# A change to a kernel

A Trainium2 kernel in Tile. Each change is traced through the code before it is run; then its result is given, and at the end why.

## The inputs

From the reference program:

~~~python
D_MODEL = 1024
BATCH = 1
SEQ = 256
DEPTH = 2
HEAD_DIM = 64
H_GDN = (3 * D_MODEL) // (8 * HEAD_DIM)
H_MOBA = D_MODEL // (4 * HEAD_DIM)
H_MLSTM = D_MODEL // HEAD_DIM - H_GDN - H_MOBA
W_GDN = H_GDN * HEAD_DIM
W_MOBA = H_MOBA * HEAD_DIM
W_MLSTM = H_MLSTM * HEAD_DIM
MIX_WIDTH = W_GDN + W_MOBA + W_MLSTM
CONV_WIDTH = 4
GDN_CHUNK = 64
MLSTM_CHUNK = 64
MOBA_BLOCK = 256
MOBA_TOPK = 3
MOBA_Q_BLOCK = 128
D_FF = 2816
N_SUB = 3
ALPHA = (2 * DEPTH) ** 0.25
BETA_INIT = (8 * DEPTH) ** -0.25
ADA_INIT = 0.1
LN_EPS = 1e-5
NORM_EPS = 1e-6
IN_SIZES = [3 * W_GDN, H_GDN, H_GDN, W_GDN,
            3 * W_MOBA,
            2 * W_MLSTM, W_MLSTM, H_MLSTM, H_MLSTM, W_MLSTM]
IN_SPLITS = [int(s) for s in np.cumsum(IN_SIZES)[:-1]]
D_IN = int(sum(IN_SIZES))
N_MEM = 256
DA_HEADS = 4
DA_HEAD_DIM = 64
DA_V_DIM = 2 * DA_HEAD_DIM
DA_WIDTH = DA_HEADS * DA_V_DIM
HG_HEADS = 4
HG_DK = 128
HG_DV = 128
HG_WIDTH = HG_HEADS * HG_DV
HG_CHUNK = 64
HG_MIN_FORGET = 1e-20
def setup_inputs(seed=0):
    out = dict(first_inputs(seed))
    for name, value in second_inputs(seed + 1).items():
        if name != "x":
            out[name + "_2"] = value
    return out
def setup_inputs(seed=0):
    import zlib
    import numpy as np
    out = dict(_drawn_inputs(seed))
    spreads = {}
    factors = {'gdn_norm': 25.454,
     'mlstm_i_bias': 64.0,
     'mlstm_norm': 7.145,
     'da_lambda_2': 3.352,
     'da_norm_g_2': 21.668,
     'hg_lb_fwd_2': 8.0,
     'hg_lb_bwd_2': 23.265,
     'hg_norm_g_2': 29.475,
     'conv_b_2': 6.688,
     'mem_2': 2.938,
     'w_mem_kv_2': 2.975}
    for name, (base, spread) in spreads.items():
        noise = np.random.default_rng([zlib.crc32(name.encode()), seed]).standard_normal(out[name].shape)
        drawn = base * np.exp(spread * noise) if base else spread * noise
        out[name] = __import__('jax').numpy.asarray(drawn.astype(out[name].dtype))
    for name, factor in factors.items():
        out[name] = (out[name] * factor).astype(out[name].dtype)
    return out
~~~

## The kernel

This version passes the check below. Parts that the changes do not touch are left out, as marked.

~~~python
import itertools
import math
from contextlib import ExitStack, nullcontext
import numpy as np
import concourse.bass as bass
import concourse.tile as tile
from concourse import mybir
F32 = mybir.dt.float32
F32R = mybir.dt.float32r
U8 = mybir.dt.uint8
AF = mybir.ActivationFunctionType
ALU = mybir.AluOpType
AX = mybir.AxisListType
PSUM = bass.MemoryType.PSUM
P = 128
D = 1024
S = 256
KT = D // P
DFF = 2816
NG = DFF // 256
CH = 2048
GW = 384 + 24
ALPHA = 4 ** 0.25
LN_EPS = 1e-5
NORM_EPS = 1e-6
# ... lines 26 to 30 left out
def _small(i):
    out = []
    for l in range(2):
# ... lines 34 to 39 left out
        out.append((f"gnorm{l}", _fcols(np.tile(i["gdn_norm"][l], 2))))
# ... lines 41 to 96 left out
def _win1(w):
# ... lines 98 to 102 left out
    first = np.ascontiguousarray(_chunks_cols(w[:, gates], GW)[0].reshape(P, 2, -1).transpose(1, 0, 2))
# ... lines 104 to 106 left out
    last = _chunks_cols(t[:, n:n + P], P)[0]
# ... lines 108 to 126 left out
ADA = [i + j for i in range(8) for j in (0, 8)] + list(range(16, 24))
# ... lines 128 to 130 left out
def _win2(w):
    c = lambda n, t, m=1: np.arange(n * 512 + t * P, n * 512 + (t + m) * P)
    ff, fb, q, hi, hg, dq, dk, dv, mx = 4, 5, 3, 6, 7, 0, 1, 2, 8
# ... lines 134 to 188 left out
    for _ in weaver(tasks, width):
        pass
class Chunk:
    def __init__(self, net, n, ring):
        self.net, self.raw, self.half, self.ring, self.parts = net, [], n // 2, ring, []
    def hi(self, late=False):
        t, m = self.ring.parts.tile([P, CH // 2], F32R, tag="hi", name="hi"), self.half
        self.net.pin(self.net.nc.scalar.copy(t[:, :m], self.raw[len(self.parts)]), late)
        self.parts.append((t,))
    def lo(self, late=False):
        i, m = [len(p) for p in self.parts].index(1), self.half
        (h,) = self.parts[i]
        t = self.ring.parts.tile([P, CH // 2], F32R, tag="lo", name="lo")
        self.net.pin(self.net.nc.vector.tensor_tensor(out=t[:, :m], in0=self.raw[i], in1=h[:, :m].bitcast(F32), op=ALU.subtract), late)
        self.parts[i] = (h, t)
    def split(self):
        self.hi()
        self.lo()
# ... lines 207 to 209 left out
class Down:
    def __init__(self, net, y, n):
        self.net, self.y, self.n, self.i = net, y, n, 0
        self.kept = []
    def add(self, c, hh, hl):
        i, n = self.i, self.n
        self.i += 1
        self.kept.append((i, c, hh, hl))
# ... lines 218 to 220 left out
        elif i == n - 1:
# ... lines 222 to 226 left out
    def part(self, t, columns):
        mm = self.net.nc.tensor.matmul
        for i, c, hh, hl in self.kept:
            for kk in range(2):
                h, l = (x[kk][:, t * P:(t + 1) * P] for x in (hh, hl))
                w = [(self.y[2 * t + j], *c(kk * D + j * 512, 512)) for j in columns]
                for y, wh, _ in w:
                    mm(y, h, wh, start=i == 0 and kk == 0, stop=False)
                for y, _, wl in w:
                    mm(y, h, wl, start=False, stop=False)
# ... lines 237 to 248 stand in the diff
    def __init__(self, ctx, tc, a, soff, off):
        self.tc, self.nc, self.a = tc, tc.nc, a
        self.soff, self.off = soff, off
        self.where = {}
        nc = tc.nc
        ent = ctx.enter_context
        self.const = ent(tc.tile_pool(name="const", bufs=1))
        self.ring = Ring(tc, ent, "main", 3, 5)
        self.xp = ent(tc.tile_pool(name="xp", bufs=1))
        self.rp = ent(tc.tile_pool(name="rp", bufs=1))
        self.r = ent(tc.tile_pool(name="xap", bufs=1)).tile([P, 2, D], F32, name="res")
        self.rows_made = []
        self.tmp = ent(tc.tile_pool(name="tmp", bufs=2))
        self.adap = ent(tc.tile_pool(name="adap", bufs=2))
        self.dram = ent(tc.tile_pool(name="kvd", bufs=1, space=bass.MemoryType.DRAM))
        self.kv, self.kv_todo = {}, [(l, n) for l in range(2) for n in range(4)]
# ... lines 265 to 271 stand in the diff
    def load_small(self):
        nc, small, src = self.nc, self.small, self.a["small"]
# ... lines 274 to 286 left out
    def constants(self, pool, j):
        nc = self.nc
        for kind, dt in (("consts", F32), ("masks", U8), ("sels", F32R)):
# ... lines 290 to 297 left out
            else:
                with self.tc.tile_pool(name="mskf", bufs=1) if j == 2 else nullcontext(self.rp) as tmp:
                    f = tmp.tile([P, CH] if j < 2 else [P, n], F32, name="mskf", tag="r")[:m, :n]
# ... lines 301 to 304 left out
    def cs(self, name):
        return self.where[name]
    mk = cs
    def sel(self, f):
        return self.cs("sel")[:, 10 - 2 * f:10 - 2 * f + P]
# ... lines 310 to 316 stand in the diff
        ring = ring or self.ring
        c, t = Chunk(self, n, ring), self.load(src, n, ring)
        c.raw = [t[:, :n // 2], t[:, n // 2:n]]
        return c
    def chunk(self, src, n=CH, ring=None):
        c = self.begin(src, n, ring)
        c.split()
        c.split()
        return c
    def ahead(self, srcs, first, beside):
        self.first = cs = [self.begin(*src) for src in srcs]
        do = [iter((c.hi, c.lo, c.hi, c.lo)) for c in cs]
        for i in first:
            next(do[i])()
        self.todo = {k: [next(do[i]) for i in v] for k, v in beside.items()}
    def between(self, step):
        for do in self.todo.pop(step, ()):
            do(late=True)
    def pin(self, i, late=True):
        if late:
            self.tc.keep_in_program_order(i)
    def mm3(self, out, wh, wl, xh, xl, start, stop):
        mm = self.nc.tensor.matmul
        mm(out, wh, xh, start=start, stop=False)
        mm(out, wl, xh, start=False, stop=False)
        mm(out, wh, xl, start=False, stop=stop)
    def load_c(self, pool):
        nc, a = self.nc, self.a
        self.cb = pool.tile([P, D], F32, name="cb")
        c, one = self.cb[:1], self.temp("sq")[:1, :P]
        nc.sync.dma_start(c, a["c"][0:1, :])
        nc.vector.memset(one, 1.0)
        for j in range(2):
# ... lines 350 to 370 stand in the diff
        b = self.sm(f"ada_b{l}")[:, s * 24:(s + 1) * 24]
        v = nc.vector
        if part == 0:
            v.tensor_tensor(out=acc[:, 0:16], in0=acc[:, 0:16], in1=b[:, 0:16], op=ALU.add)
            v.tensor_scalar(out=acc[:, 8:16], in0=acc[:, 8:16], scalar1=1.0, scalar2=None, op0=ALU.add)
        else:
            f = 1.0 if s == 1 else 0.5
            v.tensor_tensor(out=acc[:, 16:24], in0=acc[:, 16:24], in1=b[:, 16:24], op=ALU.add)
            v.tensor_scalar(out=acc[:, 16:24], in0=acc[:, 16:24], scalar1=1.0, scalar2=f, op0=ALU.add, op1=ALU.mult)
        return acc
    def new_x(self):
        return [self.xp.tile([P, KT, S], F32R, tag=t, name=t) for t in ("xh", "xl")]
    def make_xf(self, f, src, A, B, xh, xl, between=lambda: None):
        nc = self.nc
        t = self.temp("xm")
        to = lambda t: self.pin(nc.scalar.activation(out=t, in_=src[:, f], func=AF.Identity, scale=A[:, f:f + 1], bias=B[:, f:f + 1]))
# ... lines 387 to 389 left out
        self.pin(nc.vector.tensor_tensor(out=xl[:, f], in0=t, in1=xh[:, f].bitcast(F32), op=ALU.subtract))
    def start(self, c1, w, ada):
# ... lines 392 to 394 left out
        r = self.rp.tile([P, KT, S], F32, tag="r", name="r")
        xh, xl = self.new_x()
        with ExitStack() as ctx:
            ring = Ring(self.tc, ctx.enter_context, "s", 4, 6)
# ... lines 399 to 405 stand in the diff
                    nc.sync.dma_start(r[:, f:f + 2].rearrange("p k s -> p (k s)"), a["xT"][:, f * S:(f + 2) * S])
                c = self.begin(w[f], ring=ring)
                mod, b = self.ada_out[0, 0], self.sm("ada_b0")
                pair = mod[:, f:f + 9:8]
                self.pin(v.tensor_tensor(out=pair, in0=pair, in1=b[:, f:f + 9:8], op=ALU.add))
                self.pin(v.tensor_scalar(out=mod[:, 8 + f:9 + f], in0=mod[:, 8 + f:9 + f], scalar1=1.0, scalar2=None, op0=ALU.add))
                c.hi(True)
                def rest():
                    c.lo(True)
                    c.hi(True)
                    c.lo(True)
# ... lines 417 to 423 stand in the diff
        self.pin(self.nc.scalar.copy(hi, src), late)
        self.nc.vector.tensor_tensor(out=lo, in0=src, in1=hi.bitcast(F32), op=ALU.subtract)
    def first_products(self, pw, xh, xl, also=lambda k: None):
        w = lambda i, k: [(pw[i], n, *self.first[i](k * 256 + n * P, P)) for n in range(2)]
        last = len(pw) - 1
        for k in range(KT):
            also(k)
            self.products_k(k, sum((w(i, k) for i in range(last)), []), xh, xl)
            if k < KT // 2:
                self.products_k(k, w(last, k), xh, xl)
        for k in range(KT // 2, KT):
            self.products_k(k, w(last, k), xh, xl)
    def products_k(self, k, w, xh, xl):
# ... lines 437 to 441 left out
        for p, n, wh, wl in w:
            mm(p[:, n * S:(n + 1) * S], wh, xl[:, k], start=False, stop=k == KT - 1 and n == 1)
    def ffn(self, wa, wb, xh, xl, conv, extra, fill, gate, made=()):
        nc = self.nc
# ... lines 446 to 452 stand in the diff
            up = lambda g: [self.chunk(wa[n]) for n in range(max(2 * g, ready), 2 * g + 2) if n < 2 * NG]
            for g in range(NG):
                if g < len(made):
                    pab = made[g]
                elif g == 0:
# ... lines 458 to 460 left out
                else:
                    pab = pab[2:] if g == 1 and not made else []
                    pab += [pwt() for _ in cs]
                    for c, pw in zip(cs, pab[-len(cs):]):
                        for n in range(2):
                            self.gemm_b(pw, c, xh, xl, n)
                cs = up(g + 1)
# ... lines 468 to 475 stand in the diff
                    for n in range(2):
                        self.conv3(conv, h[:, n * S:(n + 1) * S], pab[0][:, n * S:(n + 1) * S], 2 * g + n)
# ... lines 478 to 483 left out
                self.split(h, hh, hl)
                held.append((self.begin(wb[g], ring=ring if g or not made else None), *((t[:, :S], t[:, S:]) for t in (hh, hl))))
                if g >= len(made) // 2 - 1:
                    for c, *_ in held:
                        for _ in range(2):
                            c.hi(bool(made) and g < len(made) or conv is not None and g == 0)
                            c.lo(conv is not None and g == 0)
                extra(g, side)
                if gate is not None and g == NG - 3:
                    gate = self.row(gate, F.tile([P, D], F32, bufs=1, tag="gate", name="gate"))
                if fill and g == 3:
                    mem = self.memory(side, *(F.tile([P, KT, S], F32R, bufs=1, tag=t, name=t) for t in ("memh", "meml")))
# ... lines 496 to 504 stand in the diff
            cs = [(l, n, self.chunk(self.a[f"wkv{l}"][n])) for l, n in self.kv_todo[:k]]
            del self.kv_todo[:k]
            halves = itertools.chain(*(self.kv_chunk(F, l, n, c, *mem, pwt, out) for l, n, c in cs))
            def run(k=None):
                for _ in itertools.islice(halves, k):
                    pass
            return run
        return begin
    def kv_chunk(self, F, l, n, c, mmh, mml, pwt, out):
        pw = pwt()
        for j in range(4):
# ... lines 516 to 518 left out
            else:
                self.gemm_a(pw, c, mmh, mml, 256, ts=(j // 2,), ks=ks)
# ... lines 521 to 527 left out
    def conv3(self, l, out, ps, f):
# ... lines 529 to 531 left out
        nc.scalar.activation(out=out, in_=ps, func=AF.Identity, scale=w[1], bias=self.sm(f"cb{l}")[:, f:f + 1])
        nc.vector.scalar_tensor_tensor(out=out[:, 1:], in0=ps[:, :S - 1], scalar=w[0], in1=out[:, 1:], op0=ALU.mult, op1=ALU.add)
        nc.vector.scalar_tensor_tensor(out=out[:, :S - 1], in0=ps[:, 1:], scalar=w[2], in1=out[:, :S - 1], op0=ALU.mult, op1=ALU.add)
    def table(self, name):
        if self.loaded != name:
            with self.tc.issue_after(self.silu.ins):
                self.tc.keep_in_program_order(self.nc.scalar.preload_act_table_set(name))
        self.loaded = None
    def temp(self, name, dt=F32):
        return self.tmp.tile([P, S], dt, bufs={"sq": 3, "xm": 4}.get(name, 1), tag=name, name=name)
    def row(self, cols, out):
        d = self.dram.tile([1, D], F32, name=f"row{len(self.rows_made)}")
        self.rows_made.append(d)
# ... lines 545 to 547 left out
    def rows(self, j):
        t = self.rp.tile([P, 2 * D], F32, tag="r", name="rows")
        self.nc.sync.dma_start(t, self.a["rows"][j:j + 1, :].partition_broadcast(P))
# ... lines 551 to 570 stand in the diff
            bn = self.stats()
# ... lines 572 to 608 stand in the diff
    def norm(self, y, gate, banks, fill, A, B, first=0, again=None):
        nc = self.nc
        self.normal(y, gate, again)
        self.between(-1)
        xh, xl = self.new_x()
        def each(f, p):
            t = self.temp("xm")
            a, b = A[:, f:f + 1], B[:, f:f + 1]
            nc.scalar.activation(out=xh[:, f], in_=p, func=AF.Identity, scale=a, bias=b)
            if f % 2 == 0:
                nc.vector.tensor_scalar(out=t, in0=p, scalar1=a, scalar2=b, op0=ALU.mult, op1=ALU.add)
            else:
                nc.scalar.activation(out=t, in_=p, func=AF.Identity, scale=a, bias=b)
            nc.vector.tensor_tensor(out=xl[:, f], in0=t, in1=xh[:, f].bitcast(F32), op=ALU.subtract)
            self.between(f)
        self.feature_major(banks, fill, first, each)
        return xh, xl
    def residual(self, rows):
        v = self.nc.vector
        for t in range(2):
            r = self.r[:, t]
            if rows is None:
                self.pin(v.tensor_scalar(out=r, in0=r, scalar1=ALPHA, scalar2=None, op0=ALU.mult))
                continue
            self.pin(v.scalar_tensor_tensor(out=r, in0=r, scalar=ALPHA, in1=rows[0], op0=ALU.mult, op1=ALU.mult))
            self.pin(v.scalar_tensor_tensor(out=r, in0=rows[1], scalar=ALPHA, in1=r, op0=ALU.mult, op1=ALU.add))
# ... lines 635 to 641 left out
    def gemm_b(self, pw, c, xh, xl, n, width=256, ks=range(KT)):
        for k in ks:
            self.mm3(pw[:, n * S:(n + 1) * S], *c(k * width + n * P, P), xh[:, k], xl[:, k], k == 0, k == KT - 1)
    def gemm_a(self, pw, c, xh, xl, width, ts=(0, 1), ks=range(KT)):
# ... lines 646 to 654 left out
    def rsqrt(self, src, scale, eps, last=False):
# ... lines 656 to 666 left out
        hi, lo = (self.temp(k, F32R)[:p, :n] for k in ("s1", "s2"))
# ... lines 668 to 675 left out
    def spread(self, out, sel, parts):
        for i, p in enumerate(parts):
            self.nc.tensor.matmul(out, sel, p, start=i == 0, stop=i == 1)
    def conv_silu(self, ps, taps, nf, f, dst, apart=None):
# ... lines 680 to 682 left out
        nc.scalar.activation(out=t, in_=ps, func=AF.Copy, scale=w(3))
# ... lines 684 to 692 left out
    def mixer1(self, l, xh, xl, extra, keep, gate):
        nc, a = self.nc, self.a
        v, sc, mm = nc.vector, nc.scalar, nc.tensor.matmul
        cs = self.cs
        with ExitStack() as ctx:
            M = ctx.enter_context(self.tc.tile_pool(name="m1", bufs=1, reuse_waits="tile"))
            W = ctx.enter_context(self.tc.tile_pool(name="m1v", bufs=2, reuse_waits="tile"))
            py = lambda: self.psy.tile([P, 512], F32, tag="y", name="py")
# ... lines 701 to 707 stand in the diff
            pg, pw0 = [pwt(), pwt()], pz()
            for k in range(KT):
                wh, wl = (ga, gb)[k // 4](k % 4 * GW, GW)
                for t in range(2):
                    ah, al = xh[:, k, t * P:(t + 1) * P], xl[:, k, t * P:(t + 1) * P]
                    for i, (x, w) in enumerate(((ah, wh), (ah, wl), (al, wh))):
                        mm(pg[t][:, :GW], x, w, start=k == 0 and i == 0, stop=k == KT - 1 and i == 2)
                self.products_k(k, [(pw0, n, *c0(k * 256 + n * P, P)) for n in range(2)], xh, xl)
            self.table("natural_log_exp_and_others")
            G = M.tile([P, 2, 24], F32, tag="G", name="G")
            bias = self.sm(f"gbias{l}")
            for t in range(2):
                v.tensor_tensor(out=G[:, t, 0:18], in0=pg[t][:, 384:402], in1=bias, op=ALU.add)
# ... lines 721 to 731 left out
            sc.activation(out=s0, in_=s0, func=AF.Exp, scale=-1.0)
# ... lines 733 to 741 left out
            gl = M.tile([P, 2, 12], F32, tag="gl", name="gl")
# ... lines 743 to 745 left out
            nb = M.tile([P, 2, 6], F32, tag="nb", name="nb")
# ... lines 747 to 760 left out
            def feature_tile(f, ps):
# ... lines 762 to 766 left out
                elif f < 8:
                    sc.copy(bq[:, f - 6], ps)
                elif f < 10:
                    for j, r in enumerate(HALVES):
                        sc.copy(bk[2 * (f - 8) + j][r], ps[r])
                elif f < 13:
                    self.conv_silu(ps, self.sm(f"gconv{l}"), 9, f - 4, vf[:, f - 10])
                elif f < 16:
                    self.conv_silu(ps, self.sm(f"mconv{l}"), 6, f - 13, mq[:, f - 13])
                elif f < 19:
                    self.conv_silu(ps, self.sm(f"mconv{l}"), 6, f - 13, self.temp("xm"), mk[2 * (f - 16):2 * (f - 16) + 2])
                elif f < 22:
                    sc.activation(out=zo[:, f - 16], in_=ps, func=AF.Tanh, scale=0.5)
                else:
                    t = zo[:, f - 22]
                    sc.activation(out=t, in_=ps, func=AF.Tanh, scale=0.5)
                    v.scalar_tensor_tensor(out=t, in0=t, scalar=1.0, in1=ps, op0=ALU.add, op1=ALU.mult)
            def tiles(n, c):
                if n == 0:
                    pw = pw0
                else:
                    pw = pz() if n == 1 else pwt()
                    for j in range(2):
                        self.gemm_b(pw, c, xh, xl, j)
                        if j == 0:
# ... lines 792 to 798 stand in the diff
                pw = pwt()
                for t in range(2):
                    self.gemm_a(pw, c, xh, xl, 256, ts=(t,))
# ... lines 802 to 810 left out
            def products():
                win = lambda n: (a[f"win{l}"][n],)
                todo = [(tiles, n, win(n)) for n in range(5)] + [(tokens, 12, win(12))]
                todo += [(tiles, n, win(n)) for n in range(5, 12)]
                todo += [(odd, None, (a[f"win_odd{l}"], KT * P))] + [(None, None, (a[f"wout{l}"][0],))]
                cs = [None]
                for i, (do, n, _) in enumerate(todo[:-1]):
                    cs.append(self.chunk(*todo[i + 1][2]))
                    yield from do(n, cs[i])
                cs_out.append(cs[-1])
# ... lines 821 to 823 left out
            def more(n):
                nonlocal done
                for _ in range(n):
# ... lines 827 to 829 left out
            def beside(chain, every):
                for i, _ in enumerate(chain):
                    if i % every == every - 1:
                        more(1)
            upto(1)
            L = M.tile([P, 6, 384], F32, tag="L", name="L")
# ... lines 836 to 844 stand in the diff
                mm(d[:, 256:384], cs("gt"), R[:, 256:384], start=False, stop=True)
                sc.activation(out=L[:, h], in_=d[:, 0:384], func=AF.Exp)
# ... lines 847 to 849 left out
            keep()
            upto(6)
            self.gdn_norm_qk(pss, qk, gk, py)
            for n in range(3):
                more(1)
                for h in (2 * n, 2 * n + 1):
                    self.gdn_scores(h, gk[h], qk[:, 3 + h // 2], L, An, nb, py)
                lw = L[:, 2 * n:2 * n + 2]
                for b in (0, 256):
                    v.tensor_tensor(out=lw[:, :, b:b + P], in0=lw[:, :, b:b + P], in1=cs("le")[:, None, :].to_broadcast([P, 2, P]), op=ALU.mult)
            DT = M.tile([P, 12, P], F32, tag="DT", name="DT")
            D = self.rp.tile([P, 12, P], F32, tag="r", name="D")
            heads = [self.moba_head(h, W, bq[:, h // 2], bk[h], vb, pz, bq[:, h // 2]) for h in range(4)]
            beside(weaver([self.gdn_invert(i0, W, An, D, DT, py) for i0 in (0, 4, 8)] + heads, 5), 2)
            upto(15)
            for f in range(3):
                p = py()
                for b in range(2):
                    nc.tensor.transpose(p[:, b * P:(b + 1) * P], vf[:, f, b * P:(b + 1) * P], cs("ident"))
# ... lines 869 to 877 left out
            early, late = self.new_x(), [M.tile([P, 3, S], F32R, tag=t, name="mhl") for t in ("vf", "gv")]
            upto(27)
            gate = self.row(gate, self.rp.tile([P, CH], F32, tag="r", name="gate")[:, :CH // 2])
# ... lines 881 to 892 left out
            hi, lo = ([e[:, f] for f in OUT1[:5]] + [t[:, f] for f in range(3)] for e, t in zip(early, late))
# ... lines 894 to 903 left out
    def gdn_norm_qk(self, pss, qk, gk, py):
        rs = self.rsqrt(pss[:, :S], 1.0, NORM_EPS)
# ... lines 906 to 925 left out
    def gdn_invert(self, i0, W, An, D, DT, py):
        nc = self.nc
        v, sc, mm = nc.vector, nc.scalar, nc.tensor.matmul
        at = lambda i: An[:, i // 2, (i % 2) * 256:(i % 2) * 256 + P]
        D, DT = D[:, i0:i0 + 4], DT[:, i0:i0 + 4]
# ... lines 931 to 959 left out
    def gdn_finish(self, l, M, W2, An, At, DT, gv, be, qk, py):
        nc = self.nc
        v, sc, mm = nc.vector, nc.scalar, nc.tensor.matmul
# ... lines 963 to 965 left out
        lo, hi = slice(0, 64), slice(64, 128)
# ... lines 967 to 1005 left out
        rs = self.rsqrt(ss[:, :S], 1.0 / 64, NORM_EPS)
# ... lines 1007 to 1015 left out
            nc.tensor.transpose(t[:, b * P:(b + 1) * P], p_sb[:, b * P:(b + 1) * P], self.cs("ident"))
# ... lines 1017 to 1023 left out
    def masked_max(self, out, p, mx):
        for t, (x, y) in enumerate(((0, 128), (128, 384))):
            self.nc.vector.tensor_tensor_reduce(out=out[:, x:y], in0=p[:, x:y], in1=self.cs("neg")[:, 128:] if t == 0 else self.cs("neg"),
                                                scale=1.0, scalar=-3e38, op0=ALU.add, op1=ALU.max, accum_out=mx[:, t:t + 1])
# ... lines 1028 to 1031 left out
    def moba_head(self, h, W, q, k, vb, pz, out):
        nc = self.nc
        v, sc = nc.vector, nc.scalar
# ... lines 1035 to 1041 left out
        for t, (x, y) in enumerate(((0, 128), (128, 384))):
            sc.activation(out=s[:, x:y], in_=s[:, x:y], func=AF.Exp, scale=0.125, bias=mx[:, t:t + 1], accum_out=mx[:, 2 + t:3 + t])
        v.reciprocal(out=mx[:, 2:4], in_=mx[:, 2:4])
        for t, (x, y) in enumerate(((0, 128), (128, 384))):
            sc.activation(out=s[:, x:y], in_=s[:, x:y], func=AF.Copy, scale=mx[:, 2 + t:3 + t])
        yield
        yield from self.probs_out(W, s, h, vb, pz, out)
    def mlstm_sums(self, M, gl, py):
        mm, cs = self.nc.tensor.matmul, self.cs
        lf = gl[:, :, 6:12]
        p = py()
        mm(p[:, 0:6], cs("le"), lf[:, 0], start=True, stop=True)
        mm(p[:, 6:12], cs("ones"), lf[:, 0], start=True, stop=False)
        mm(p[:, 6:12], cs("le"), lf[:, 1], start=False, stop=True)
# ... lines 1056 to 1058 left out
    def mlstm_head(self, h, W, G, gl, nbt, q, k, vc, pz, out):
        nc = self.nc
        v, sc, mm = nc.vector, nc.scalar, nc.tensor.matmul
        cs = self.cs
        lf = gl[:, :, 6:12]
        ip = G[:, :, 12:18]
# ... lines 1065 to 1073 stand in the diff
        mm(d[:, 128:256], cs("ones"), R[:, 0:128], start=False, stop=True)
        e = W.tile([P, 512], F32, bufs=3, tag="U", name="e")[:, :384]
# ... lines 1076 to 1079 left out
        for t, (x, y) in enumerate(((0, 128), (128, 384))):
            sc.activation(out=e[:, x:y], in_=e[:, x:y], func=AF.Exp, bias=mx[:, t:t + 1])
        sc.activation(out=mx[:, 2:4], in_=mx[:, 0:2], func=AF.Exp)
        p = pz()
        self.scores(q, k, p)
        for t, (x, y) in enumerate(((0, 128), (128, 384))):
            v.tensor_tensor_reduce(out=e[:, x:y], in0=p[:, x:y], in1=e[:, x:y], scale=0.125, scalar=0.0, op0=ALU.mult, op1=ALU.add,
                                   accum_out=mx[:, 4 + t:5 + t])
# ... lines 1088 to 1094 left out
    def mlstm_norm(self, l, W2, mq, zo, py):
        nc = self.nc
        v, sc, mm = nc.vector, nc.scalar, nc.tensor.matmul
        cs = self.cs
# ... lines 1099 to 1109 left out
        rs = self.rsqrt(ss[:, :S], 1.0 / 64, NORM_EPS, True)
# ... lines 1111 to 1141 left out
        self.pin(nc.scalar.activation(out=self.sin, in_=ang, func=AF.Sin))
        self.pin(nc.scalar.activation(out=self.cos, in_=k, func=AF.Sin))
    def lower_bounds(self, pool, l):
        nc = self.nc
        v, sc = nc.vector, nc.scalar
# ... lines 1147 to 1169 left out
        self.pin(sc.activation(out=lam[:, 0:2], in_=lam[:, 0:2], func=AF.Exp))
# ... lines 1171 to 1175 left out
    def mixer2(self, l, xh, xl, keep, pool):
        nc, a = self.nc, self.a
        v, sc, mm = nc.vector, nc.scalar, nc.tensor.matmul
        cs = self.cs
        with ExitStack() as ctx:
            M = ctx.enter_context(self.tc.tile_pool(name="m2", bufs=1, reuse_waits="tile"))
            W = ctx.enter_context(self.tc.tile_pool(name="m2v", bufs=2, reuse_waits="tile"))
# ... lines 1183 to 1191 left out
            gate = M.tile([P, 4, S], F32, tag="gate", name="gate")
# ... lines 1193 to 1223 left out
            def hgrn_in(hp, part):
                if part == 0:
                    hpair[hp] = [M.tile([P, 2, 2, S], F32, tag=t, name=t) for t in ("F", "XQ", "XK")]
                    hpair[hp].append(W.tile([P, 2, S], F32, bufs=1, tag="hq", name="hq"))
# ... lines 1228 to 1304 left out
        v, sc, mm = nc.vector, nc.scalar, nc.tensor.matmul
# ... lines 1306 to 1352 left out
    def rms_heads(self, W, o4, gain, scale, py):
        nc = self.nc
        v, sc, mm = nc.vector, nc.scalar, nc.tensor.matmul
# ... lines 1356 to 1360 left out
        rs = self.rsqrt(ss[:, :S], scale, NORM_EPS, True)
# ... lines 1362 to 1380 left out
                nc.tensor.transpose(t[:, b * S + tt * P:b * S + (tt + 1) * P], pr[tt][:, b * P:(b + 1) * P], self.cs("ident"))
# ... lines 1382 to 1388 left out
    def diff_head(self, h, dq, dk, dv, lam, W, pz, dst):
        nc = self.nc
        v, sc, mm = nc.vector, nc.scalar, nc.tensor.matmul
# ... lines 1392 to 1397 left out
        for c, p in enumerate(ps):
# ... lines 1399 to 1402 left out
            for t in range(2):
                sc.activation(out=e[:, t * S:(t + 1) * S], in_=p[:, t * S:(t + 1) * S], func=AF.Exp, scale=0.125, bias=m[:, t:t + 1],
                              accum_out=mx[:, 4 + 2 * c + t:5 + 2 * c + t])
# ... lines 1406 to 1409 left out
        pr = []
# ... lines 1411 to 1418 left out
    def mem_head(self, h, mq, mk, mv, hi, lo, W, pz):
        nc = self.nc
        v, sc, mm = nc.vector, nc.scalar, nc.tensor.matmul
        scale = 128 ** -0.5
# ... lines 1423 to 1430 left out
        for t in range(2):
            sc.activation(out=e[:, t * S:(t + 1) * S], in_=p[:, t * S:(t + 1) * S], func=AF.Exp, scale=scale, bias=mx[:, t:t + 1],
                          accum_out=mx[:, 2 + t:3 + t])
# ... lines 1434 to 1438 left out
        self.split(o[:, :S], hi, lo)
    def dump(self, y, g, b, out):
        nc = self.nc
        self.normal(y, None)
        o = self.rp.tile([P, KT, S], F32, tag="r", name="o")
        def each(f, p):
            if f % 2 == 0:
                nc.scalar.activation(out=o[:, f], in_=p, func=AF.Identity, scale=g[:, f:f + 1], bias=b[:, f:f + 1])
# ... lines 1447 to 1450 left out
def program(tc, a, soff, off):
    nc = tc.nc
    with ExitStack() as ctx:
# ... lines 1454 to 1474 stand in the diff
        win2 = lambda l: [(a[f"win2{l}"][i],) for i in range(3)]
        wup = lambda l: [(a[f"wup{l}"][i],) for i in range(3)]
        ph = ExitStack()
        n.psum(ph, "wwwwyyyy")
        xh, xl, small = n.start(c1, a["w13_00"], ada)
        rows = None
        def rest():
            nc.sync.dma_start(n.r, a["xr"])
# ... lines 1483 to 1495 stand in the diff
            return n.ffn(wa, wb, xh, xl, conv, beside, key in fills, gate, made)
        def keep():
            n.residual(rows)
        for l in range(2):
            for s in range(3):
                last = (l, s) == (1, 2)
                mod = n.ada_out[l, s]
                with ph:
                    if (l, s) != (0, 0):
                        n.psum(ph, "zzzyyyww" if s == 1 else "wwwwyyyy")
# ... lines 1506 to 1512 stand in the diff
                        again = n.rows(5)
                        more = fill(2)
                        n.ahead(win2(0), *TIGHT)
                        xh, xl = n.norm(y, gate, "ywww", more, n.sm("lnig"), n.sm("lnib"), 4, again)
                        rows = n.rows(6)
                    else:
# ... lines 1519 to 1521 left out
                        n.ahead(*((w13(l, 1), *TIGHT) if s == 1 else (win1(l), *GATES) if s == 0 else (w13(1, 0), *ROOM)))
                        xh, xl = n.norm(y, gate, "yyyy" if s == 2 else "yyww", more, *nxt)
                        rows = n.rows(3 * l + s)
                    next(run, None)
                ph = ExitStack()
        first.close()
        c2 = ctx.enter_context(tc.tile_pool(name="c2", bufs=1))
        n.constants(c2, 2)
        for l in range(2):
            with ExitStack() as ph:
                n.psum(ph, "zzzyywww")
                y = n.mixer2(l, xh, xl, keep, c2)
                n.ahead(wup(l), *TIGHT)
                xh, xl = n.norm(y, None, "yyww", no_fill(0), n.sm(f"lnag{l}"), n.sm(f"lnab{l}"))
                rows = n.rows(7 + 2 * l)
            with ExitStack() as ph:
                n.psum(ph, "wwwwyyyy")
                run = ffn(a[f"wup{l}"], a[f"wdn{l}"], l, lambda ring: None, (2 + l, 1))
                y, _, fill = next(run)
# ... lines 1541 to 1561 left out
~~~

## The check

Each version is built for the chip and then run in the instruction-level simulator with its race detector on. The run must end, and the outputs must be finite and agree with the reference within bounds. A version can fail by a data race, a semaphore race, a deadlock, NaN or inf, wrong values, a read of memory that it has not written, or a refusal by the build. The simulator fills memory that was never written with NaN and refuses most reads of bytes that still belong to an earlier tile. Tile gives a tile its slot at its first write; tiles of one tag take their slots in the order in which the code first writes them, while other ready work may be reordered; a deadlock over slots is found when the kernel is built.

## Change 1, to the kernel above

~~~diff
--- before.py
+++ after.py
@@ -237,12 +237,13 @@
                 for y, wh, _ in w:
                     mm(y, l, wh, start=False, stop=i == self.n - 1 and kk == 1)
 ROOM = (0, 0, 1), {-1: (1, 2, 2), 2: (0,), 3: (0, 1), 4: (1,), 7: (2, 2)}
-TIGHT = (0,), {-1: (0, 1, 1), 0: (2,), 1: (2,), 2: (0,), 3: (0, 1), 4: (1,), 7: (2, 2)}
+TIGHT = (0, 0), {-1: (1, 1), 0: (2,), 1: (2,), 2: (0,), 3: (0, 1), 4: (1,), 7: (2, 2)}
 GATES = (0, 0, 1), {-1: (1, 0), 0: (0,), 2: (2,), 3: (2, 1), 4: (1,), 6: (2, 2)}
 def no_fill(k):
     return lambda k=None: None
 class Ring:
-    def __init__(self, tc, enter, name, raw, parts):
+    def __init__(self, tc, enter, name, raw, parts, size=CH):
+        self.size = size
         self.raw = enter(tc.tile_pool(name="raw" + name, bufs=raw, reuse_waits="tile"))
         self.parts = enter(tc.tile_pool(name="hi" + name, bufs=parts, reuse_waits="tile")) if parts else None
 class Net:
@@ -265,7 +266,7 @@
         ns = sum(v[1] for v in soff.values())
         self.small = self.const.tile([P, ns], F32, name="small")
         self.ada_out = {}
-        self.first, self.todo, self.lag, self.loaded = [], {}, 0, None
+        self.first, self.todo, self.loaded = [], {}, None
     def psum(self, ctx, order):
         for n in dict.fromkeys(order):
             setattr(self, "ps" + n, ctx.enter_context(self.tc.tile_pool(name="ps" + n, bufs=order.count(n), space=PSUM, reuse_waits="tile")))
@@ -310,7 +311,8 @@
     def selt(self, f):
         return self.cs("selt")[:, f * P:(f + 1) * P]
     def load(self, src, n=CH, ring=None):
-        t = (ring or self.ring).raw.tile([P, CH], F32, tag="raw", name="raw")
+        ring = ring or self.ring
+        t = ring.raw.tile([P, ring.size], F32, tag="raw", name="raw")
         self.nc.sync.dma_start(t[:, :n], src)
         return t
     def begin(self, src, n=CH, ring=None):
@@ -350,21 +352,19 @@
             p = self.psw.tile([P, 512], F32, tag="w", name="pw")
             nc.tensor.matmul(p, one, c[:, j * 512:(j + 1) * 512], start=True, stop=True)
             nc.scalar.activation(out=self.cb[:, j * 512:(j + 1) * 512], in_=p, func=AF.Silu)
-    def ada_chunk(self, l, n, ring=None, late=False):
-        nc = self.nc
+    def ada_begin(self, l, n, j, ring=None):
         s = n // 12
-        if n % 12 == 0:
+        if n % 12 == 0 and j == 0:
             self.ada_out[l, s] = self.adap.tile([P, 24], F32, tag="ada", bufs=4, name="ada")
+        return l, n, j, self.load(self.a[f"ada{l}"][n][:, j * D:(j + 1) * D], D, ring)
+    def ada_tile(self, l, n, j, t):
+        s = n // 12
+        f = ADA[(n % 12) * 2 + j]
         acc = self.ada_out[l, s]
-        t = self.load(self.a[f"ada{l}"][n], ring=ring)
-        for j in range(2):
-            f = ADA[(n % 12) * 2 + j]
-            pr = self.tc.cur_priority
-            self.tc.cur_priority = pr + self.lag
-            i = nc.vector.tensor_tensor_reduce(out=t[:, j * D:(j + 1) * D], in0=t[:, j * D:(j + 1) * D], in1=self.cb, scale=1.0,
-                                               scalar=0.0, op0=ALU.mult, op1=ALU.add, accum_out=acc[:, f:f + 1])
-            self.tc.cur_priority = pr
-            self.pin(i, late)
+        self.pin(self.nc.vector.tensor_tensor_reduce(out=t[:, :D], in0=t[:, :D], in1=self.cb, scale=1.0, scalar=0.0, op0=ALU.mult,
+                                                     op1=ALU.add, accum_out=acc[:, f:f + 1]))
+        if j == 1 and (n % 12 == 11 or n % 12 == 7 and (l, s) != (0, 0)):
+            self.ada_done(l, s, n % 12 == 11)
     def ada_done(self, l, s, part):
         nc = self.nc
         acc = self.ada_out[l, s]
@@ -399,7 +399,7 @@
             self.load_c(c1)
             pws = [p.tile([P, 512], F32, tag=t, name="pw") for p, t in ((self.psy, "y"), (self.psw, "w")) for _ in range(4)]
             for f in range(KT):
-                ada(1, None, True)
+                ada()
                 if f == 0:
                     next(small)
                 if f % 2 == 0:
@@ -417,7 +417,6 @@
                 self.make_xf(f, r, mod[:, 8:16], mod[:, 0:8], xh, xl, rest)
                 for i in (0, 4):
                     self.products_k(f, [(pws[j], n, *c(j * 256 + n * P, P)) for j in range(i, i + 4) for n in range(2)], xh, xl)
-        self.lag = 150
         self.first = [pws[i:i + 2] for i in range(0, 8, 2)]
         return xh, xl, small
     def split(self, src, hi, lo, late=False):
@@ -446,7 +445,7 @@
         with ExitStack() as ctx:
             F = ctx.enter_context(self.tc.tile_pool(name="ffn", bufs=2, reuse_waits="tile"))
             ring = Ring(self.tc, ctx.enter_context, "2", 1, 4)
-            side = Ring(self.tc, ctx.enter_context, "3", 1, 0)
+            side = Ring(self.tc, ctx.enter_context, "3", 2, 0, CH // 2)
             pwt = lambda: self.psw.tile([P, 512], F32, tag="w", name="pw")
             held = []
             ready = 2 * len(made)
@@ -468,8 +467,10 @@
                 if g == len(made) // 2:
                     y = [self.psy.tile([P, 512], F32, tag="y", name="y") for _ in range(4)]
                     down = Down(self, y, NG)
+                extra(g, side, False)
                 while held and g >= len(made) // 2:
                     down.add(*held.pop(0))
+                extra(g, side, False)
                 h = F.tile([P, 512], F32, tag="h", name="h")
                 if conv is not None:
                     u = F.tile([P, 512], F32, tag="cu", name="cu")
@@ -496,9 +497,11 @@
             down.add(*held.pop())
             yield y, gate, self.filler(mem, F, pwt) if fill else no_fill
     def memory(self, ring, hi, lo):
-        m = self.load(self.a["memT"], ring=ring).rearrange("p (k s) -> p k s", k=KT)
-        for k in range(0, KT, 2):
-            self.split(m[:, k:k + 2], hi[:, k:k + 2], lo[:, k:k + 2], True)
+        n = (ring or self.ring).size // S
+        for h in range(0, KT, n):
+            m = self.load(self.a["memT"][:, h * S:(h + n) * S], n * S, ring).rearrange("p (k s) -> p k s", s=S)
+            for k in range(0, n, 2):
+                self.split(m[:, k:k + 2], hi[:, h + k:h + k + 2], lo[:, h + k:h + k + 2], True)
         return hi, lo
     def filler(self, mem, F, pwt, out=dict(bufs=1, tag="kvo")):
         def begin(k):
@@ -551,20 +554,20 @@
         return t[:, :D], t[:, D:]
     def deviation(self, bn):
         nc = self.nc
-        v = nc.vector
+        v, pin = nc.vector, self.pin
         s = self.adap.tile([P, 8], F32, bufs=2, tag="dev", name="dev")
         mean, var, x, y, rs, nb = (s[:, i:i + 1] for i in range(6))
-        v.bn_aggr(out=s[:, 0:2], in_=bn)
+        pin(v.bn_aggr(out=s[:, 0:2], in_=bn))
         nc.scalar.activation(out=y, in_=var, func=AF.Abs_reciprocal_sqrt, bias=self.cs("eps"))
-        v.tensor_scalar(out=x, in0=var, scalar1=LN_EPS, scalar2=-0.5, op0=ALU.add, op1=ALU.mult)
-        v.scalar_tensor_tensor(out=x, in0=x, scalar=y, in1=y, op0=ALU.mult, op1=ALU.mult)
-        v.scalar_tensor_tensor(out=rs, in0=x, scalar=1.5, in1=y, op0=ALU.add, op1=ALU.mult)
-        v.scalar_tensor_tensor(out=nb, in0=mean, scalar=-1.0, in1=rs, op0=ALU.mult, op1=ALU.mult)
+        pin(v.tensor_scalar(out=x, in0=var, scalar1=LN_EPS, scalar2=-0.5, op0=ALU.add, op1=ALU.mult))
+        pin(v.scalar_tensor_tensor(out=x, in0=x, scalar=y, in1=y, op0=ALU.mult, op1=ALU.mult))
+        pin(v.scalar_tensor_tensor(out=rs, in0=x, scalar=1.5, in1=y, op0=ALU.add, op1=ALU.mult))
+        pin(v.scalar_tensor_tensor(out=nb, in0=mean, scalar=-1.0, in1=rs, op0=ALU.mult, op1=ALU.mult))
         return mean, rs, nb
     def stats(self):
         return self.adap.tile([P, 2, 6], F32, bufs=2, tag="bn", name="bn")
     def normal(self, y, gate, again=None):
-        v, sc = self.nc.vector, self.nc.scalar
+        v, sc, pin = self.nc.vector, self.nc.scalar, self.pin
         self.table(RSQRT)
         for t in range(2):
             r = self.r[:, t]
@@ -572,37 +575,36 @@
             for j in range(2):
                 c, p = slice(j * 512, (j + 1) * 512), y[2 * t + j]
                 if gate is not None:
-                    v.tensor_tensor(out=p, in0=p, in1=gate[:, c], op=ALU.mult)
-                v.tensor_tensor(out=r[:, c], in0=p, in1=r[:, c], op=ALU.add)
-                v.bn_stats(out=bn[:, j], in_=r[:, c])
+                    pin(v.tensor_tensor(out=p, in0=p, in1=gate[:, c], op=ALU.mult))
+                pin(v.tensor_tensor(out=r[:, c], in0=p, in1=r[:, c], op=ALU.add))
+                pin(v.bn_stats(out=bn[:, j], in_=r[:, c]))
             mean, rs, nb = self.deviation(bn)
             if again is not None:
                 bn = self.stats()
                 for j in range(2):
                     c = slice(j * 512, (j + 1) * 512)
-                    v.scalar_tensor_tensor(out=r[:, c], in0=r[:, c], scalar=mean, in1=again[0][:, c], op0=ALU.subtract, op1=ALU.mult)
-                    v.scalar_tensor_tensor(out=r[:, c], in0=r[:, c], scalar=rs, in1=again[1][:, c], op0=ALU.mult, op1=ALU.add)
-                    v.bn_stats(out=bn[:, j], in_=r[:, c])
+                    pin(v.scalar_tensor_tensor(out=r[:, c], in0=r[:, c], scalar=mean, in1=again[0][:, c], op0=ALU.subtract, op1=ALU.mult))
+                    pin(v.scalar_tensor_tensor(out=r[:, c], in0=r[:, c], scalar=rs, in1=again[1][:, c], op0=ALU.mult, op1=ALU.add))
+                    pin(v.bn_stats(out=bn[:, j], in_=r[:, c]))
                 mean, rs, nb = self.deviation(bn)
             for j in range(4):
                 x = r[:, j * 256:(j + 1) * 256]
-                if j % 2 == 0:
-                    v.tensor_scalar(out=x, in0=x, scalar1=mean, scalar2=rs, op0=ALU.subtract, op1=ALU.mult)
-                else:
+                if t == 1 and j % 2 == 0:
+                    pin(v.tensor_scalar(out=x, in0=x, scalar1=mean, scalar2=rs, op0=ALU.subtract, op1=ALU.mult))
+                elif t == 1:
                     sc.activation(out=x, in_=x, func=AF.Identity, scale=rs, bias=nb)
+            if t == 0:
+                sc.activation(out=r, in_=r, func=AF.Identity, scale=rs, bias=nb)
     def feature_major(self, banks, fill, first, each):
         fill(first)
         ps = [getattr(self, "ps" + k).tile([P, 512], F32, tag=k, name="pt") for k in banks]
         def flip(t, f):
             self.nc.tensor.transpose(ps[f // 2][:, f % 2 * S + t * P:f % 2 * S + (t + 1) * P], self.r[:, t, f * P:(f + 1) * P],
                                      self.cs("ident"))
-        for f in range(KT // 2):
-            flip(0, f)
         fill(3)
-        for f in range(KT // 2, KT):
-            flip(0, f)
-        for f in range(KT):
-            flip(1, f)
+        for t in range(2):
+            for f in range(KT):
+                flip(t, f)
         fill()
         for f in range(KT):
             each(f, ps[f // 2][:, f % 2 * S:(f % 2 + 1) * S])
@@ -701,7 +703,7 @@
             pz = lambda: self.psz.tile([P, 512], F32, tag="z", name="pz")
             pwt = lambda: self.psw.tile([P, 512], F32, tag="w", name="pw")
             zo = M.tile([P, 6, S], F32, tag="zo", name="zo")
-            side = Ring(self.tc, ctx.enter_context, "3", 1, 0)
+            side = Ring(self.tc, ctx.enter_context, "3", 2, 0, CH // 2)
             vc = M.tile([P, 2, 384], F32, tag="vc", name="vc")
             vb = M.tile([P, 2, 256], F32, tag="vb", name="vb")
             ga, c0, gb = self.first
@@ -792,7 +794,7 @@
                             yield
                 for j in range(2):
                     feature_tile(2 * n + j, pw[:, j * S:(j + 1) * S])
-                if n > 2:
+                if n > 0:
                     extra(side)
                 yield
             def tokens(n, c):
@@ -836,9 +838,9 @@
             An = M.tile([P, 6, 384], F32, tag="An", name="An")
             for h in range(6):
                 R = W.tile([P, 384], F32, tag="R", name="R")
-                v.tensor_scalar(out=R[:, 0:128], in0=cs("le"), scalar1=gl[:, 0, h:h + 1], scalar2=None, op0=ALU.mult)
-                v.tensor_copy(R[:, 128:256], gl[:, 0, h:h + 1].to_broadcast([P, P]))
-                v.tensor_scalar(out=R[:, 256:384], in0=cs("le"), scalar1=gl[:, 1, h:h + 1], scalar2=None, op0=ALU.mult)
+                sc.activation(out=R[:, 0:128], in_=cs("le"), func=AF.Copy, scale=gl[:, 0, h:h + 1])
+                sc.activation(out=R[:, 128:256], in_=cs("ones"), func=AF.Copy, scale=gl[:, 0, h:h + 1])
+                sc.activation(out=R[:, 256:384], in_=cs("le"), func=AF.Copy, scale=gl[:, 1, h:h + 1])
                 d = py()
                 mm(d[:, 0:256], cs("gt"), R[:, 0:256], start=True, stop=False)
                 mm(d[:, 128:256], cs("ones"), R[:, 256:384], start=False, stop=False)
@@ -1065,9 +1067,9 @@
         R = W.tile([P, 384], F32, tag="R", name="R")
         for b in range(2):
             x = b * 256
-            v.tensor_scalar(out=R[:, x:x + P], in0=cs("ident"), scalar1=ip[:, b, h:h + 1], scalar2=None, op0=ALU.mult)
+            sc.activation(out=R[:, x:x + P], in_=cs("ident"), func=AF.Copy, scale=ip[:, b, h:h + 1])
             v.scalar_tensor_tensor(out=R[:, x:x + P], in0=cs("gt"), scalar=lf[:, b, h:h + 1], in1=R[:, x:x + P], op0=ALU.mult, op1=ALU.add)
-        v.tensor_copy(R[:, 128:256], lf[:, 1, h:h + 1].to_broadcast([P, P]))
+        sc.activation(out=R[:, 128:256], in_=cs("ones"), func=AF.Copy, scale=lf[:, 1, h:h + 1])
         d = pz()
         mm(d[:, 0:128], cs("le"), R[:, 0:128], start=True, stop=False)
         mm(d[:, 128:384], cs("le"), R[:, 128:384], start=False, stop=False)
@@ -1454,21 +1456,24 @@
         n = Net(ctx, tc, a, soff, off)
         first = ExitStack()
         c1 = first.enter_context(tc.tile_pool(name="c1", bufs=1))
-        todo = [(l, s, c) for l in range(2) for s in range(3) for c in range(12)]
-        def ada(k, ring=None, late=False):
-            for _ in range(k):
-                l, s, c = todo.pop(0)
-                n.ada_chunk(l, s * 12 + c, ring, late)
-                if c == 11 or c == 7 and (l, s) != (0, 0):
-                    n.ada_done(l, s, c == 11)
+        todo = [(l, n, j) for l in range(2) for n in range(36) for j in range(2)]
+        coming = []
+        def ada():
+            ts = [n.ada_begin(*todo.pop(0)) for _ in range(2)]
+            for t in ts:
+                n.ada_tile(*t)
         def steps(total, count):
             left = [total, count]
             def call(ring=None):
-                if left[1] > 0:
-                    k = -(-left[0] // left[1])
-                    left[0] -= k
-                    left[1] -= 1
-                    ada(k, ring, left[1] == count - 1)
+                k = -(-left[0] // left[1]) if left[1] else 0
+                left[0] -= k
+                left[1] -= k > 0
+                for _ in range(k):
+                    if len(coming) == 2:
+                        n.ada_tile(*coming.pop(0))
+                    coming.append(n.ada_begin(*todo.pop(0), ring))
+                if k == 0 and coming:
+                    n.ada_tile(*coming.pop(0))
             return call
         w13 = lambda l, j: [(a[f"w13_{l}{j}"][i],) for i in range(3)]
         win1 = lambda l: [(a[f"win_gate{l}"][0], 4 * GW), (a[f"win{l}"][0],), (a[f"win_gate{l}"][1], 4 * GW)]
@@ -1483,13 +1488,13 @@
             n.constants(n.const, 0)
             next(small)
             n.constants(c1, 1)
-        share = {(0, 0): 12, (0, 1): 12, (0, 2): 16, (1, 0): 14, (1, 1): 6, (1, 2): 4}
+        share = {(0, 0): 32, (0, 1): 16, (0, 2): 40, (1, 0): 32, (1, 1): 0, (1, 2): 8}
         fills = {(0, 0), (0, 2), (1, 0), (1, 2), (2, 1)}
         def ffn(wa, wb, conv, extra, key, gate=None, made=()):
-            def beside(i, ring):
-                if i == len(made) // 2 and made:
+            def beside(i, ring, end=True):
+                if end and i == len(made) // 2 and made:
                     rest()
-                if i == 1 + len(made) // 2:
+                if end and i == 1 + len(made) // 2:
                     keep()
                 if i > 0:
                     extra(ring)
@@ -1506,7 +1511,7 @@
                     if s == 1:
                         run = n.mixer1(l, xh, xl, steps(share[l, s], 9), keep, mod[:, 16:24])
                     else:
-                        run = ffn(a[f"w13_{l}{s // 2}"], a[f"w2_{l}{s // 2}"], None, steps(share[l, s], 9), (l, s), mod[:, 16:24],
+                        run = ffn(a[f"w13_{l}{s // 2}"], a[f"w2_{l}{s // 2}"], None, steps(share[l, s], 27), (l, s), mod[:, 16:24],
                                   n.first if (l, s) == (0, 0) else ())
                     y, gate, fill = next(run)
                     if last:
~~~

### Trace

1. The hunks in order:
   - `TIGHT` moves chunk 0's first `lo` from step -1 into `first`.
   - `Ring` gains `size`. `self.lag` goes. `load` uses `ring.size`.
   - `ada_chunk` splits into `ada_begin` (1024-column DMA, tag "raw") and `ada_tile` (pinned reduce into `acc`).
   - `start` calls `ada()`.
   - The side rings of `ffn` and `mixer1` become 2 slots of 1024 columns. `ffn` calls `extra` three times per g.
   - `memory` loads in halves from the side ring.
   - `deviation` and `normal` are pinned; row tile 0 is normalised by one ACT instruction.
   - `feature_major` runs `fill(3)` before all flips.
   - `mixer1` calls `extra` from n=1.
   - R in the gates and in `mlstm_head` is built by ACT.
   - `steps` keeps a two-entry queue `coming`. `share` now counts tiles. `beside` gains `end`.

2. `TIGHT`: does each chunk still get hi, lo, hi, lo? Chunk 0: two in `first`, then steps 2 and 3. Chunk 1: two at -1, then 3 and 4. Chunk 2: steps 0, 1, 7, 7. Four each, in the same per-tag order as before.

3. Tile count: 2·36·2 = 144. `start` takes 8·2 = 16, and the shares 32+16+40+32+0+8 give 128. The sum is 144, so `todo` is never popped empty.

4. Is `coming` empty when each side pool closes?
   - FFN: g=0 is cut by `if i > 0`, leaving 10·3 = 30 calls against count 27. With 32, k is 2 for five calls and then 1 for 22. Calls 28 and 29 take `if k == 0 and coming`, and both entries drain.
   - Mixer: n=1..11 gives 11 calls against 9. With 16, k is 2 seven times, then 1, 1; calls 10 and 11 drain.
   - Share 0: k=0 and an empty queue, so nothing happens.
   - Share 8: eight single begins, then two draining calls.

   At most two loads are unconsumed, because the pop precedes the begin when the length is 2.

5. Is every modulation vector ready?
   - `start` fills n=0..7 of (0,0).
   - Phase (0,0) adds n=8..11 first, the gate columns 16..23, well before `g == NG - 3` = 8, then all of (0,1).
   - Phase (0,1) fills n=24..31, the shift and scale of (0,2).
   - Phase (0,2) fills its gate first, then (1,0), then n=12..15 of (1,1).
   - Phase (1,0) fills n=16..31.
   - Phase (1,2) fills its own gate.

   `ada_done` fires at j==1 of n%12 = 7 or 11, with part 0 skipped for (0,0), whose bias `start` adds. Tag "ada" has four slots. The fifth tile, (1,1), is first written in phase (0,2) and takes (0,0)'s slot, idle by then.

6. `ada_begin` reads `[:, j * D:(j + 1) * D]` of a 2048-wide chunk into `t[:, :D]`, and `ada_tile` touches only `t[:, :D]`, so no unwritten column is read. In `start` the main ring has three slots of 2048 columns, and two loads precede their reduces.

7. `memory`: size 1024 gives n=4, so h=0 and 4. The load covers 4·256 = 1024 columns, `rearrange` infers k=4, and k=0, 2 write `hi[:, 0:2], [2:4], [4:6], [6:8]`. All eight slices are written.

8. Slots at `if fill and g == 3`: both side slots hold `coming` entries c0 and c1, whose reduces come later in the code. Can the memory halves wait for ever?
   - m0 needs c0's slot. c0's reduce is issued at g=4's first `extra`. It needs its DMA and `cb`, neither fed by memory.
   - m1 needs c1's slot, freed at the next call.
   - The new load behind m1 needs m0's slot, freed after m0's ACT copies and vector subtractions; these need only m0.
   - The pinned copies of m1 need c1, whose reduce precedes the new tile's.

   No cycle results if pins order only pinned instructions. Were a pin to hold an instruction behind every earlier one on VectorE, the unpinned subtraction of `split` would precede c0's reduce and the cycle would close. The printed lines speak against that: `table` adds `issue_after(self.silu.ins)` beside its pin, which would be redundant. This remains the weakest point.

9. Do the pins in `normal` make a loop? Their inputs are y, gate, r, the rows, and ACT's `y` inside `deviation`. That ACT work needs `var` from the pinned `bn_aggr` before it and the table load. Step -1's pinned `lo` comes after all of it. No pinned predecessor depends on a successor.

10. Row tile 0: `activation(out=r, in_=r, scale=rs, bias=nb)` covers all 1024 columns, computing r·rs − mean·rs, the same value as before. Row tile 1 keeps its four quarters, both branches guarded by `t == 1`.

11. `feature_major`: banks are taken at first write. For the "ywww" call with `fill(2)` the order becomes chunk 0's pw, chunk 1's pw, then three pt tiles. Five tiles over four "w" banks need chunk 0's pw evacuated. By the printed count of four steps per chunk, `fill(4)` reaches the end of that chunk; its evacuation lines are left out. The old order also had to take ps[1], pw1, ps[2], ps[3], so the demand is equal. For "yyww" the two w tiles already came after `fill(3)`. Each transpose writes its own 128 columns and accumulates nothing.

12. ACT building R: `AF.Copy` takes a [P,1] scale, as the `moba_head` line does with `mx`. `cs("ones")` serves as a stationary operand with 128-row products, so it is 128×128 ones; times the scale it equals the broadcast. Columns 0..383 are all written before `mm(d...)`, and in `mlstm_head` ACT's write precedes the VectorE read-modify-write by a tracked dependency. The Trainium skill's ScalarE page lists copy as filler in every table set, so no switch can spoil it.

13. `beside` with `end=False` skips `rest` and `keep`, so each still runs once, at the last call of its g. For `made`, `rest` at g=2 precedes `keep` at g=3. Side bytes are 2·4 KiB against 1·8 KiB, with no growth.

14. Weighing: counts, slices and operands all close. The riskiest new access is the m0 load behind c0 and c1 in the two-slot side ring. It closes because the freeing reduce, `self.pin(self.nc.vector.tensor_tensor_reduce(...`, waits on nothing that memory produces. A build deadlock there is the remaining risk if pins act more strongly. The forecast is a pass.

Verdict before the run: it passes the check (chance of passing: 70 in 100).

### Result

The version passed the check.

## Why change 1 passed

A near version read memory that it had not written, or went out of bounds:

~~~text
RuntimeError: Attempt to read data for sbuf tensor ada_7621 (id: 959) accessed memory that's potentially conflicting with
  - ada_808 (line 358, 
~~~

From that version to this one:

~~~diff
--- before.py
+++ after.py
@@ -1465,16 +1465,14 @@
         def steps(total, count):
             left = [total, count]
-            def call(ring=None, last=False):
-                if left[1] > 0:
-                    k = -(-left[0] // left[1])
-                    left[0] -= k
-                    left[1] -= 1
-                    for _ in range(k):
-                        if len(coming) == 2:
-                            n.ada_tile(*coming.pop(0))
-                        coming.append(n.ada_begin(*todo.pop(0), ring))
-                else:
-                    while coming:
+            def call(ring=None):
+                k = -(-left[0] // left[1]) if left[1] else 0
+                left[0] -= k
+                left[1] -= k > 0
+                for _ in range(k):
+                    if len(coming) == 2:
                         n.ada_tile(*coming.pop(0))
+                    coming.append(n.ada_begin(*todo.pop(0), ring))
+                if k == 0 and coming:
+                    n.ada_tile(*coming.pop(0))
             return call
         w13 = lambda l, j: [(a[f"w13_{l}{j}"][i],) for i in range(3)]
@@ -1512,5 +1510,5 @@
                         n.psum(ph, "zzzyyyww" if s == 1 else "wwwwyyyy")
                     if s == 1:
-                        run = n.mixer1(l, xh, xl, steps(share[l, s], 10), keep, mod[:, 16:24])
+                        run = n.mixer1(l, xh, xl, steps(share[l, s], 9), keep, mod[:, 16:24])
                     else:
                         run = ffn(a[f"w13_{l}{s // 2}"], a[f"w2_{l}{s // 2}"], None, steps(share[l, s], 27), (l, s), mod[:, 16:24],
~~~

The weak point is phase (1,2), whose own gate columns are made while the phase runs. The branch `if g == NG - 3` = 8 passes `mod[:, 16:24]` to `self.row`. By then `beside` has called `steps` 24 times (three per g, g=1..8).

With 8 tiles over 27 calls, calls 1 to 8 each begin one tile and reduce the first six, leaving two in `coming`. From call 9, k is 0, and `if k == 0 and coming:` reduces one per call. Calls 9 (g=3) and 10 (g=4) finish columns 22 and 23, and the last also runs `ada_done`. The gate is complete four trips early.

The near version drained only in the `else` of `if left[1] > 0:`, first reached at call 28 (g=10). At g=8 columns 22 and 23 were unwritten. The (1,2) tile is the sixth of tag "ada" with `bufs=4`, so it likely sits in the slot of (0,1). That fits "ada_7621 ... potentially conflicting with ada_808"; the message does not name the phase.

The deciding rule comes from the check and the message: the simulator refuses most reads of bytes that still belong to an earlier tile. Tile orders a read after writes traced before it, not after one traced later. A chip run was not run.

The trace in hindsight. The forecast was right. Steps 4 and 5 came nearest: step 4 has "eight single begins, then two draining calls", which is correct, but it tests only whether `coming` is empty when the pool closes. Step 5 says "Phase (1,2) fills its own gate" and never places that against g=8, having done so only for (0,0); the deciding risk was left unchecked. Step 8 is false where it says "both side slots hold `coming` entries c0 and c1" for every fill: in (1,2) call 9 has already reduced one, leaving one, and (2,1) has none. Its line that c1's slot is "freed at the next call" is also false for (0,2): with 40 tiles over 27 calls k is 2 up to call 13, so call 10 reduces both c0 and c1. The pass settles its doubt about pins and a build deadlock. Step 8 guessed at how pins act; step 11 rested on left-out evacuation lines.

To carry over. When a change queues work and drains it later, check that the last queued write is traced before its first consumer, using the trip where the share runs out early, and not only that the queue is empty at the end.
